# Rework of the kernel tail: evacuation of the running sum, folding into `t_ps`, accumulation of the last block, and the semaphore counts around them

A Trainium2 kernel in Tile, reviewed for correctness before it was run.

## The reference

~~~python
import numpy as np
def setup_inputs():
    B, S, D = 8, 8192, 512
    return {
        "x": np.random.randn(B, S, D).astype(np.float32),
        "lengths": np.random.randint(16, S, size=(B,)).astype(np.int64),
        "w": np.random.randn(D, D).astype(np.float32),
    }
def reference(x, lengths, w):
    B, S, D = x.shape
    pos = np.arange(S)[None, :, None]
    mask = (pos < lengths[:, None, None]).astype(np.float32)
    masked = x * mask
    cs = np.cumsum(masked, axis=1)
    midpoints = (lengths // 2).clip(0)
    b_idx = np.arange(B)
    mid_features = cs[b_idx, midpoints, :]
    return np.matmul(mid_features[:, None, :], w).squeeze(1).astype(np.float32)
import numpy as _np_drawn
_drawn = setup_inputs
def setup_inputs():
    _np_drawn.random.seed(118111574)
    return _drawn()
~~~

## The kernel before

This version passed the check below.

~~~python
from contextlib import ExitStack
import concourse.bass as bass
import concourse.tile as tile
from concourse import mybir
from concourse._compat import with_exitstack
F32 = mybir.dt.float32
I32 = mybir.dt.int32
BF16 = mybir.dt.bfloat16
ALU = mybir.AluOpType
ds = bass.ds
P = 128
@with_exitstack
def kernel_body(
    ctx: ExitStack,
    tc: tile.TileContext,
    x: bass.AP,
    lengths: bass.AP,
    w: bass.AP,
    out: bass.AP,
):
    nc = tc.nc
    ctx.enter_context(nc.allow_non_contiguous_dma(reason="lengths"))
    B, S, D = x.shape
    G = 4
    BLK = P * G
    NB = S // 2 // BLK
    NP = 5
    KC = D // P
    PARTS = [(256, 0, 2, 4), (128, 1, 4, 4), (64, 3, 4, 2)]
    WT = B + G * B
    xf = x.rearrange("b s d -> (b s) d")
    lens_words = lengths.tensor.reshape([B]).bitcast(I32).ap().rearrange("(o t) -> o t", o=1)
    ctx.enter_context(
        tc.tile_critical(sync_engine=mybir.EngineType.Pool, no_gpsimd_drain=True)
    )
    def sb(name, shape, dt=F32):
        return ctx.enter_context(nc.sbuf_tensor(name, shape, dt))
    def ps(name, shape):
        return ctx.enter_context(nc.psum_tensor(name, shape, F32))
    def sem(name):
        return tc.alloc_semaphore(name)
    xt = sb("xt", [P, 2, NP, G, D])
    last = sb("last", [P, G, D])
    rem = sb("rem", [P, 2, G, D])
    wt = sb("wt", [P, KC, D])
    lens1 = sb("lens1", [1, 2 * B], I32)
    n_i = sb("n_i", [1, B], I32)
    n_f = sb("n_f", [1, B])
    cut = sb("cut", [1, 1])
    blk_i = sb("blk_i", [1, B + 1], I32)
    ones = sb("ones", [1, P])
    cnt = sb("cnt", [P, B], I32)
    cap = sb("cap", [P, B, G], I32)
    pid = sb("pid", [P, 1], I32)
    m4 = sb("m4", [P, 1], I32)
    sh = sb("sh", [P, 1], I32)
    bits = sb("bits", [P, G], I32)
    thr_i = sb("thr_i", [P, 2], I32)
    thr = sb("thr", [P, G], I32)
    idle = sb("idle", [P, D], BF16)
    table = sb("table", [P, B * (WT + 1)])
    cur = sb("cur", [P, 2, WT])
    zero = sb("zero", [1, P])
    fold_i = sb("fold_i", [P, B], I32)
    fold = sb("fold", [P, B])
    s_sb = sb("s_sb", [P, D])
    t_sb = sb("t_sb", [P, KC, 32])
    o_sb = [sb(f"o_sb{h}", [B, D // 2]) for h in range(2)]
    s_ps = ps("s_ps", [P, D])
    t_ps = ps("t_ps", [P, D])
    o_ps = ps("o_ps", [P, D])
    n_ps = ps("n_ps", [P, D])
    idle_ps = ps("idle_ps", [P, D])
    s_full = [[sem(f"full{q}_{k}") for k in range(NP)] for q in range(2)]
    s_rem = [sem(f"rem{q}") for q in range(2)]
    s_cur = [sem(f"cur{q}") for q in range(2)]
    s_last = [sem(f"last{h}") for h in range(2)]
    s_zero = [sem(f"zero{q}") for q in range(2)]
    s_w, s_len1, s_go, s_out = sem("w"), sem("len1"), sem("go"), sem("out")
    s_pool, s_dve, s_pe = sem("pool"), sem("dve"), sem("pe")
    s_act, s_sum = sem("act"), sem("sum")
    def take(eng, s, n):
        eng.wait_ge(s, n).then_inc(s, -n)
    class Pairs:
        def __init__(self, eng, ready, count):
            self.eng = eng
            self.raw = [eng.alloc_register(f"n_{eng.engine.name}_{i}") for i in range(4)]
            self.t = eng.alloc_register(f"t_{eng.engine.name}")
            self.at = eng.alloc_register(f"pair_{eng.engine.name}")
            eng.reg_mov(self.at, 0)
            eng.wait_ge(ready, count)
            eng.load(self.raw, lens1[:, :4])
        def rows(self, q):
            n = self.raw[2 * q]
            self.eng.reg_alu(self.t, n, 1, ALU.logical_shift_right)
            self.eng.reg_alu(self.t, self.t, 1, ALU.add)
            self.eng.reg_alu(n, self.t, n, ALU.min)
            return n
        def step(self):
            alu, top = self.eng.reg_alu, 2 * B - 4
            alu(self.at, self.at, 4, ALU.add)
            alu(self.at, self.at, top, ALU.min)
            self.eng.load(self.raw, lens1[:, ds(self.eng.snap(self.at, min_val=0, max_val=top), 4)])
    def whole_blocks(eng, n, most, body, k=0):
        if k < most:
            with eng.If_cmp(n, BLK * (k + 1), "IS_GE"):
                body(k)
                whole_blocks(eng, n, most, body, k + 1)
    DVE_SEL, DVE_N, DVE_BLK, DVE_MASK = 1, 5, 10, 31
    DVE_LAST = DVE_MASK + 6
    nc.sync.dma_start(out=lens1[:], in_=lens_words).then_inc(s_len1, 16)
    nc.scalar.dma_start(out=wt[:], in_=w.rearrange("(p kc) d -> p kc d", kc=KC)).then_inc(s_w, 16)
    nc.sync.dma_start(
        out=xt[:, 0, 0], in_=xf[:BLK].rearrange("(p g) d -> p g d", g=G)
    ).then_inc(s_full[0][0], 16)
    block = nc.Block(no_gpsimd_drain=True)
    block.__enter__()
    def rows(eng, at, base, offset, count):
        eng.reg_alu(at, base, offset, ALU.add)
        return xf[ds(eng.snap(at), count)]
    @block.sync
    def _(sp):
        alu = sp.reg_alu
        base, at = sp.alloc_register("sp_base"), sp.alloc_register("sp_at")
        sp.reg_mov(base, 0)
        items = sp.alloc_register("sp_items")
        sp.reg_mov(items, 1)
        until = [[sp.alloc_register(f"until{q}_{k}") for k in range(NP)] for q in range(2)]
        for u in until[0] + until[1]:
            sp.reg_mov(u, 1)
        has_last, last_at = sp.alloc_register("has_last"), sp.alloc_register("last_at")
        sp.reg_mov(has_last, 0)
        sp.reg_mov(last_at, 0)
        least = sp.alloc_register("sp_least")
        sp.reg_mov(least, BLK)
        ns = Pairs(sp, s_len1, 16)
        sp.sem_inc(s_go, 1)
        with sp.Fori(0, B // 2):
            for q in range(2):
                n = ns.rows(q)
                alu(items, items, 1, ALU.add)
                if q == 0:
                    alu(n, n, least, ALU.max)
                    sp.reg_mov(least, 0)
                else:
                    with sp.If_cmp(ns.at, 2 * B - 4, "IS_GE"):
                        alu(has_last, n, 9, ALU.logical_shift_right)
                        alu(has_last, has_last, 1, ALU.min)
                        alu(last_at, has_last, 9, ALU.logical_shift_left)
                        alu(n, n, last_at, ALU.subtract)
                        alu(last_at, n, ~(BLK - 1), ALU.bitwise_and)
                        alu(last_at, last_at, base, ALU.add)
                def load(k):
                    sp.dma_start(
                        out=xt[:, q, k % NP],
                        in_=rows(sp, at, base, k * BLK, BLK).rearrange("(p g) d -> p g d", g=G),
                    ).then_inc(s_full[q][k % NP], 16)
                def load_block(k):
                    sp.wait_ge(s_sum, until[q][k % NP])
                    alu(items, items, 1, ALU.add)
                    sp.reg_mov(until[q][k % NP], items)
                    if (q, k) == (0, 0):
                        with sp.If_cmp(ns.at, 1, "IS_GE"):
                            load(k)
                    else:
                        load(k)
                whole_blocks(sp, n, NB, load_block)
                alu(base, base, S, ALU.add)
            ns.step()
        with sp.If_cmp(has_last, 1, "IS_GE"):
            from_rows = rows(sp, at, last_at, 0, BLK).rearrange("(p g) d -> p g d", g=G)
            for h in range(2):
                sp.dma_start(
                    out=last[:, 2 * h:2 * h + 2], in_=from_rows[:, 2 * h:2 * h + 2]
                ).then_inc(s_last[h], 16)
        sp.wait_ge(s_dve, DVE_LAST)
        sp.dma_start(out=out[:, :D // 2], in_=o_sb[0][:]).then_inc(s_out, 16)
    @block.scalar
    def _(act):
        alu = act.reg_alu
        base, at = act.alloc_register("act_base"), act.alloc_register("act_at")
        act.reg_mov(base, 0)
        items = act.alloc_register("act_items")
        act.reg_mov(items, 1)
        until = [act.alloc_register(f"until_rem{q}") for q in range(2)]
        for u in until:
            act.reg_mov(u, 1)
        least = act.alloc_register("act_least")
        act.reg_mov(least, 1)
        act.memzero(rem[:, 0]).then_inc(s_zero[0], 1)
        ns = Pairs(act, s_go, 1)
        t = ns.t
        with act.Fori(0, B // 2):
            for q in range(2):
                n = ns.rows(q)
                act.wait_ge(s_zero[q], 1)
                act.wait_ge(s_sum, until[q])
                alu(items, items, 1, ALU.add)
                alu(until[q], items, 1, ALU.max)
                alu(t, n, 9, ALU.logical_shift_right)
                if q == 0:
                    alu(t, t, least, ALU.max)
                    act.reg_mov(least, 0)
                alu(items, items, t, ALU.add)
                for count, start, step, g in PARTS:
                    alu(t, n, count, ALU.bitwise_and)
                    with act.If_cmp(t, 1, "IS_GE"):
                        alu(t, n, ~(2 * count - 1), ALU.bitwise_and)
                        act.dma_start(
                            out=rem[start::step, q, :g],
                            in_=rows(act, at, base, t, count).rearrange("(p g) d -> p g d", g=g),
                        ).then_inc(s_rem[q], 16)
                    with act.Else():
                        act.sem_inc(s_rem[q], 16)
                alu(at, n, ~63, ALU.bitwise_and)
                alu(at, at, base, ALU.add)
                alu(t, n, 63, ALU.bitwise_and)
                def load_last(count):
                    to = rem[3::4, q, 2:] if count > 32 else rem[3:4 * count:4, q, 2:3]
                    act.dma_start(
                        out=to,
                        in_=xf[ds(act.snap(at), count)].rearrange("(g p) d -> p g d", g=to.shape[1]),
                    ).then_inc(s_rem[q], 16)
                with act.If_cmp(t, 33, "IS_GE"):
                    load_last(64)
                with act.Else():
                    with act.If_cmp(t, 17, "IS_GE"):
                        load_last(32)
                    with act.Else():
                        with act.If_cmp(t, 1, "IS_GE"):
                            load_last(16)
                        with act.Else():
                            act.sem_inc(s_rem[q], 16)
                alu(base, base, S, ALU.add)
            ns.step()
        act.wait_ge(s_pe, B + 5)
        for j in range(2):
            copy = act.copy(out=o_sb[1][:, j * P:(j + 1) * P], in_=o_ps[64 + 32 * j:64 + 32 * j + B, :P])
        copy.then_inc(s_act, 1)
        act.wait_ge(s_act, 1)
        act.dma_start(out=out[:, D // 2:], in_=o_sb[1][:]).then_inc(s_out, 16)
    @block.gpsimd
    def _(pool):
        pool.sem_inc(s_sum, 1)
        pool.iota(pid[:], pattern=[[0, 1]], base=0, channel_multiplier=1)
        pool.iota(thr_i[:], pattern=[[P, 2]], base=0, channel_multiplier=1)
        pool.iota(fold_i[:], pattern=[[-1, B]], base=128, channel_multiplier=1).then_inc(s_pool, 1)
        pool.memset(idle[:], 1.0).then_inc(s_pool, 1)
        pool.wait_ge(s_dve, DVE_BLK)
        pool.memset(rem[:, 1], 0.0).then_inc(s_zero[1], 1)
    @block.vector
    def _(dve):
        done = 0
        def step(do, *args, **kw):
            nonlocal done
            if done:
                dve.wait_ge(s_dve, done)
            do(*args, **kw).then_inc(s_dve, 1)
            done += 1
        step(dve.memset, zero[:], 0.0)
        assert done == DVE_SEL
        step(dve.memset, ones[:], 1.0)
        dve.wait_ge(s_len1, 16)
        step(dve.tensor_scalar, out=n_i[:], in0=lens1[:, ::2], scalar1=1, scalar2=None,
             op0=ALU.logical_shift_right)
        step(dve.tensor_scalar, out=n_i[:], in0=n_i[:], scalar1=1, scalar2=None, op0=ALU.add)
        step(dve.tensor_tensor, out=n_f[:], in0=n_i[:], in1=lens1[:, ::2], op=ALU.min)
        assert done == DVE_N, done
        step(dve.tensor_copy, out=blk_i[:, :B], in_=n_f[:])
        step(dve.tensor_scalar, out=blk_i[:, :1], in0=n_f[:, :1], scalar1=BLK, scalar2=None, op0=ALU.max)
        step(dve.tensor_scalar, out=cut[:], in0=n_f[:, B - 1:], scalar1=BLK, scalar2=None, op0=ALU.is_ge)
        step(dve.tensor_copy, out=blk_i[:, B:], in_=cut[:])
        step(dve.scalar_tensor_tensor, out=blk_i[:, B - 1:B], in0=cut[:], scalar=float(-BLK),
             in1=n_f[:, B - 1:], op0=ALU.mult, op1=ALU.add)
        assert done == DVE_BLK, done
        step(dve.memset, table[:], 0.0)
        tab = table[:].rearrange("p (b q) -> p b q", b=B)
        step(dve.memset, tab[:, :, 0:1], 1.0)
        step(dve.memset, t_ps[:, :P], 0.0)
        step(dve.memset, bits[:], 256)
        step(dve.memset, thr[:], 0)
        dve.wait_ge(s_pool, 1)
        step(dve.tensor_scalar, out=m4[:], in0=pid[:], scalar1=3, scalar2=None, op0=ALU.bitwise_and)
        step(dve.tensor_scalar, out=pid[:], in0=pid[:], scalar1=1, scalar2=None, op0=ALU.bitwise_and)
        step(dve.tensor_scalar, out=sh[:], in0=m4[:], scalar1=1, scalar2=None, op0=ALU.is_gt)
        step(dve.tensor_scalar, out=sh[:], in0=sh[:], scalar1=1, scalar2=None, op0=ALU.add)
        step(dve.tensor_tensor, out=sh[:], in0=sh[:], in1=pid[:], op=ALU.mult)
        step(dve.tensor_tensor, out=bits[:], in0=bits[:], in1=sh[:].to_broadcast((P, G)),
             op=ALU.logical_shift_right)
        step(dve.tensor_scalar, out=m4[:], in0=m4[:], scalar1=3, scalar2=None, op0=ALU.is_equal)
        step(dve.tensor_tensor, out=bits[:, 2:], in0=bits[:, 2:], in1=m4[:].to_broadcast((P, 2)),
             op=ALU.subtract)
        step(dve.tensor_scalar, out=thr_i[:], in0=thr_i[:], scalar1=2, scalar2=None,
             op0=ALU.logical_shift_right)
        step(dve.tensor_tensor, out=thr[:, 2:], in0=thr_i[:], in1=m4[:].to_broadcast((P, 2)),
             op=ALU.mult)
        step(dve.tensor_scalar, out=fold_i[:], in0=fold_i[:], scalar1=31, scalar2=None,
             op0=ALU.bitwise_and)
        step(dve.tensor_scalar, out=fold[:], in0=fold_i[:], scalar1=0, scalar2=None,
             op0=ALU.is_equal)
        dve.wait_ge(s_pe, 1)
        step(dve.tensor_copy, out=cnt[:], in_=n_ps[:, :B])
        step(dve.tensor_scalar, out=table[:, :1], in0=cnt[:, :1], scalar1=BLK, scalar2=None,
             op0=ALU.is_ge)
        step(dve.tensor_tensor, out=cap[:], in0=cnt[:].unsqueeze(2).to_broadcast((P, B, G)),
             in1=bits[:].unsqueeze(1).to_broadcast((P, B, G)), op=ALU.bitwise_and)
        step(dve.tensor_tensor, out=tab[:, :, B:B + G * B:B], in0=cap[:],
             in1=thr[:].unsqueeze(1).to_broadcast((P, B, G)), op=ALU.is_gt)
        assert done == DVE_MASK, done
        for b in range(B):
            if b == 0:
                dve.wait_ge(s_dve, done)
            if b >= 2:
                dve.wait_ge(s_pe, b + 1)
            dve.tensor_copy(out=cur[:, b % 2], in_=table[:, b * WT:(b + 1) * WT]).then_inc(s_cur[b % 2], 1)
        n = [dve.alloc_register(f"n_dve_{b}") for b in range(B)]
        dve.load(n, blk_i[:, :B])
        total, due = dve.alloc_register("total"), dve.alloc_register("due")
        dve.reg_mov(total, B + 1)
        for r in n:
            dve.reg_alu(r, r, 9, ALU.logical_shift_right)
            dve.reg_alu(total, total, r, ALU.add)
        dve.reg_alu(due, total, B + 1, ALU.max)
        dve.wait_ge(s_sum, due)
        for h in range(2):
            step(dve.tensor_copy, out=s_sb[:, 2 * P * h:2 * P * (h + 1)], in_=s_ps[:, 2 * P * h:2 * P * (h + 1)])
        dve.wait_ge(s_pe, B + 3)
        for h in range(2):
            step(dve.transpose, out=t_sb[:, 2 * h:2 * h + 2].rearrange("p k c -> p (k c)"),
                 in_=t_ps[:, :P].rearrange("p (c k) -> p k c", k=KC)[:, 2 * h:2 * h + 2])
        assert done == DVE_LAST - 2
        dve.wait_ge(s_pe, B + 5)
        for j in range(2):
            step(dve.tensor_copy, out=o_sb[0][:, j * P:(j + 1) * P], in_=o_ps[32 * j:32 * j + B, :P])
    @block.tensor
    def _(pe):
        def add(j, weights, rows):
            return pe.matmul(s_ps[32 * j:32 * j + B], lhsT=weights, rhs=rows,
                             start=False, stop=False, skip_group_check=True,
                             tile_position=(0, 32 * j))
        def keep_busy():
            for _ in range(2):
                pe.matmul(idle_ps[:], lhsT=idle[:, :P], rhs=idle[:], start=True, stop=True)
        def add_column(j, weights, row, **kw):
            return pe.matmul(t_ps[32 * j:32 * j + B, :P], lhsT=weights, rhs=row[:, P * j:P * (j + 1)],
                             stop=False, skip_group_check=True, tile_position=(0, 32 * j), **kw)
        with pe.Fori(0, 2) as i:
            with pe.If(i >= 1):
                pe.wait_ge(s_dve, DVE_SEL)
                pe.matmul(s_ps[:], lhsT=zero[:], rhs=zero[:, :1].to_broadcast((1, D)), start=True,
                          stop=False, skip_group_check=True)
                pe.wait_ge(s_dve, DVE_N)
                pe.matmul(n_ps[:, :B], lhsT=ones[:], rhs=n_f[:], start=True, stop=True).then_inc(s_pe, 1)
                pe.wait_ge(s_pool, 2)
                pe.wait_ge(s_dve, DVE_BLK)
                ns = [pe.alloc_register(f"n_pe_{b}") for b in range(B + 1)]
                pe.load(ns, blk_i[:])
                pe.wait_ge(s_dve, DVE_MASK)
                with pe.Fori(0, B // 2):
                    for q in range(2):
                        keep_busy()
                        take(pe, s_cur[q], 1)
                        take(pe, s_rem[q], 16 * (len(PARTS) + 1))
                        for j in range(G):
                            mm = add(j, cur[:, q, B + j * B:2 * B + j * B], rem[:, q, j])
                            if j == 0:
                                mm.then_inc(s_pe, 1)
                        mm.then_inc(s_sum, 1)
                        n = ns[q]
                        def add_block(k):
                            if k:
                                keep_busy()
                            take(pe, s_full[q][k], 16)
                            for j in range(G):
                                mm = add(j, cur[:, q, :B], xt[:, q, k, j])
                            mm.then_inc(s_sum, 1)
                        with pe.Fori(0, -(-NB // NP)):
                            whole_blocks(pe, n, NP, add_block)
                            pe.reg_alu(n, n, NP * BLK, ALU.subtract)
                            pe.reg_alu(n, n, 0, ALU.max)
                    for to, of in zip(ns[:B], ns[2:B]):
                        pe.reg_mov(to, of)
                keep_busy()
                for j in range(4):
                    if j % 2 == 0:
                        pe.wait_ge(s_dve, DVE_MASK + 1 + j // 2)
                    mm = add_column(j, fold[:], s_sb, start=True)
                mm.then_inc(s_pe, 1)
                with pe.If_cmp(ns[B], 1, "IS_GE"):
                    keep_busy()
                    for g in range(G):
                        if g % 2 == 0:
                            pe.wait_ge(s_last[g // 2], 16)
                        for j in range(4):
                            mm = add_column(j, cur[:, 1, :B], last[:, g], start=False)
                    mm.then_inc(s_pe, 1)
                with pe.Else():
                    pe.sem_inc(s_pe, 1)
                pe.wait_ge(s_w, 16)
                for kc in range(KC):
                    if kc % 2 == 0:
                        pe.wait_ge(s_dve, DVE_MASK + 3 + kc // 2)
                    for j in range(4):
                        mm = pe.matmul(o_ps[32 * j:32 * j + B, :P], lhsT=t_sb[:, kc, :B],
                                       rhs=wt[:, kc, j * P:(j + 1) * P],
                                       start=(kc == 0), stop=(kc == KC - 1), tile_position=(0, 32 * j))
                    if kc % 2:
                        mm.then_inc(s_pe, 1)
    block.__exit__(None, None, None)
    nc.sync.wait_ge(s_out, 32)
_INS = ['x', 'lengths', 'w']
_OUTS = [((8, 512), 'float32')]
def kernel(**inputs):
    import numpy as _np
    import concourse.bacc as _bacc
    import concourse.tile as _tile
    from concourse import mybir as _mybir
    from concourse.bass_utils import run_bass_kernel_spmd as _run
    nc = _bacc.Bacc("TRN2", target_bir_lowering=False, num_devices=1)
    arrays, args = {}, []
    for name in _INS:
        a = _np.ascontiguousarray(inputs[name])
        if a.dtype.kind in "iu":
            a = a.astype(_np.int64)
        arrays[f"in_{name}_dram"] = a
        args.append(nc.dram_tensor(f"in_{name}_dram", a.shape, _mybir.dt.from_np(a.dtype), kind="ExternalInput").ap())
    for i, (shape, dtype) in enumerate(_OUTS):
        dt = _mybir.dt.from_np(_np.dtype(dtype))
        args.append(nc.dram_tensor(f"out_{i}_dram", shape, dt, kind="ExternalOutput").ap())
    with _tile.TileContext(nc) as tc:
        kernel_body(tc, *args)
    r = _run(nc, [arrays], core_ids=[0])
    got = tuple(r.results[0][f"out_{i}_dram"] for i in range(len(_OUTS)))
    return got[0]
~~~

## The change

The change shortens the serial tail after the last block. The running sum in `s_ps` is copied out by two engines, VectorE taking the first 256 columns and ScalarE the rest, and both are released by a one-element matmul that increments `s_pe`. This replaces VectorE's register arithmetic on `s_sum`. TensorE fills the wait by adding half of the last block into `t_ps` before the fold, and every matmul into `t_ps` accumulates onto the zeros that VectorE wrote at the start.

~~~diff
--- before.py
+++ after.py
@@ -106,9 +106,9 @@
             with eng.If_cmp(n, BLK * (k + 1), "IS_GE"):
                 body(k)
                 whole_blocks(eng, n, most, body, k + 1)
     DVE_SEL, DVE_N, DVE_BLK, DVE_MASK = 1, 5, 10, 31
-    DVE_LAST = DVE_MASK + 6
+    DVE_LAST = DVE_MASK + 5
     nc.sync.dma_start(out=lens1[:], in_=lens_words).then_inc(s_len1, 16)
     nc.scalar.dma_start(out=wt[:], in_=w.rearrange("(p kc) d -> p kc d", kc=KC)).then_inc(s_w, 16)
     nc.sync.dma_start(
         out=xt[:, 0, 0], in_=xf[:BLK].rearrange("(p g) d -> p g d", g=G)
@@ -232,13 +232,15 @@
                         with act.Else():
                             act.sem_inc(s_rem[q], 16)
                 alu(base, base, S, ALU.add)
             ns.step()
+        act.wait_ge(s_pe, B + 2)
+        act.copy(out=s_sb[:, 2 * P:], in_=s_ps[:, 2 * P:]).then_inc(s_act, 1)
         act.wait_ge(s_pe, B + 5)
         for j in range(2):
             copy = act.copy(out=o_sb[1][:, j * P:(j + 1) * P], in_=o_ps[64 + 32 * j:64 + 32 * j + B, :P])
         copy.then_inc(s_act, 1)
-        act.wait_ge(s_act, 1)
+        act.wait_ge(s_act, 2)
         act.dma_start(out=out[:, D // 2:], in_=o_sb[1][:]).then_inc(s_out, 16)
     @block.gpsimd
     def _(pool):
         pool.sem_inc(s_sum, 1)
@@ -312,19 +314,10 @@
                 dve.wait_ge(s_dve, done)
             if b >= 2:
                 dve.wait_ge(s_pe, b + 1)
             dve.tensor_copy(out=cur[:, b % 2], in_=table[:, b * WT:(b + 1) * WT]).then_inc(s_cur[b % 2], 1)
-        n = [dve.alloc_register(f"n_dve_{b}") for b in range(B)]
-        dve.load(n, blk_i[:, :B])
-        total, due = dve.alloc_register("total"), dve.alloc_register("due")
-        dve.reg_mov(total, B + 1)
-        for r in n:
-            dve.reg_alu(r, r, 9, ALU.logical_shift_right)
-            dve.reg_alu(total, total, r, ALU.add)
-        dve.reg_alu(due, total, B + 1, ALU.max)
-        dve.wait_ge(s_sum, due)
-        for h in range(2):
-            step(dve.tensor_copy, out=s_sb[:, 2 * P * h:2 * P * (h + 1)], in_=s_ps[:, 2 * P * h:2 * P * (h + 1)])
+        dve.wait_ge(s_pe, B + 2)
+        step(dve.tensor_copy, out=s_sb[:, :2 * P], in_=s_ps[:, :2 * P])
         dve.wait_ge(s_pe, B + 3)
         for h in range(2):
             step(dve.transpose, out=t_sb[:, 2 * h:2 * h + 2].rearrange("p k c -> p (k c)"),
                  in_=t_ps[:, :P].rearrange("p (c k) -> p k c", k=KC)[:, 2 * h:2 * h + 2])
@@ -340,11 +333,11 @@
                              tile_position=(0, 32 * j))
         def keep_busy():
             for _ in range(2):
                 pe.matmul(idle_ps[:], lhsT=idle[:, :P], rhs=idle[:], start=True, stop=True)
-        def add_column(j, weights, row, **kw):
+        def add_column(j, weights, row):
             return pe.matmul(t_ps[32 * j:32 * j + B, :P], lhsT=weights, rhs=row[:, P * j:P * (j + 1)],
-                             stop=False, skip_group_check=True, tile_position=(0, 32 * j), **kw)
+                             start=False, stop=False, skip_group_check=True, tile_position=(0, 32 * j))
         with pe.Fori(0, 2) as i:
             with pe.If(i >= 1):
                 pe.wait_ge(s_dve, DVE_SEL)
                 pe.matmul(s_ps[:], lhsT=zero[:], rhs=zero[:, :1].to_broadcast((1, D)), start=True,
@@ -379,28 +372,34 @@
                             pe.reg_alu(n, n, NP * BLK, ALU.subtract)
                             pe.reg_alu(n, n, 0, ALU.max)
                     for to, of in zip(ns[:B], ns[2:B]):
                         pe.reg_mov(to, of)
-                keep_busy()
+                pe.matmul(idle_ps[:1, :1], lhsT=idle[:, :1], rhs=idle[:, :1], start=True,
+                          stop=True).then_inc(s_pe, 1)
+                def add_last(h):
+                    pe.wait_ge(s_last[h], 16)
+                    for g in range(2 * h, 2 * h + 2):
+                        for j in range(4):
+                            mm = add_column(j, cur[:, 1, :B], last[:, g])
+                    return mm
+                with pe.If_cmp(ns[B], 1, "IS_GE"):
+                    add_last(0)
                 for j in range(4):
-                    if j % 2 == 0:
-                        pe.wait_ge(s_dve, DVE_MASK + 1 + j // 2)
-                    mm = add_column(j, fold[:], s_sb, start=True)
-                mm.then_inc(s_pe, 1)
+                    if j == 0:
+                        pe.wait_ge(s_dve, DVE_MASK + 1)
+                    if j == 2:
+                        pe.wait_ge(s_act, 1)
+                    mm = add_column(j, fold[:], s_sb)
                 with pe.If_cmp(ns[B], 1, "IS_GE"):
-                    keep_busy()
-                    for g in range(G):
-                        if g % 2 == 0:
-                            pe.wait_ge(s_last[g // 2], 16)
-                        for j in range(4):
-                            mm = add_column(j, cur[:, 1, :B], last[:, g], start=False)
+                    mm = add_last(1)
                     mm.then_inc(s_pe, 1)
                 with pe.Else():
-                    pe.sem_inc(s_pe, 1)
+                    pe.matmul(idle_ps[:1, :1], lhsT=idle[:, :1], rhs=idle[:, :1], start=True,
+                              stop=True).then_inc(s_pe, 1)
                 pe.wait_ge(s_w, 16)
                 for kc in range(KC):
                     if kc % 2 == 0:
-                        pe.wait_ge(s_dve, DVE_MASK + 3 + kc // 2)
+                        pe.wait_ge(s_dve, DVE_MASK + 2 + kc // 2)
                     for j in range(4):
                         mm = pe.matmul(o_ps[32 * j:32 * j + B, :P], lhsT=t_sb[:, kc, :B],
                                        rhs=wt[:, kc, j * P:(j + 1) * P],
                                        start=(kc == 0), stop=(kc == KC - 1), tile_position=(0, 32 * j))
~~~

## The check

The check is the build for the chip, then a run in the instruction-level simulator with its race detector on. The run must end, and the outputs must be finite and agree with the reference within bounds. The ways it can end:

A. it passes
B. a data race: two accesses to the same memory (SBUF, PSUM or DRAM) that nothing orders, a PSUM bank conflict among them
C. a semaphore race: a wait that different increments can meet, or an increment or clear that is not ordered with a wait and can change what the wait sees
D. deadlock or hang: instructions wait on each other for ever, whether the build finds the cycle, the simulator stops, or the run times out
E. NaN or inf turns up in an output or on the way
F. wrong values: finite, but they differ from the reference by more than the check allows
G. a read of memory that was never written or still holds another tile's data, or an access out of bounds
H. the build refuses the kernel: no space, an operand or instruction that the hardware rules do not allow, or a check of the builder such as low-precision accumulation
I. the chip stops the program with an error

## The review, before the run

**Two engines evacuating `s_ps` (least trusted).** `s_ps` is `[128, 512]` fp32, which is 2 KiB per partition and so exactly one PSUM bank.
- ScalarE runs `act.wait_ge(s_pe, B + 2)` and then `act.copy(out=s_sb[:, 2 * P:], in_=s_ps[:, 2 * P:])`.
- VectorE runs `dve.wait_ge(s_pe, B + 2)` and then copies `s_ps[:, :2 * P]`.

Both are released by the same increment to 10, and no semaphore runs between them. Both cover all 128 partitions, hence all four quadrants of that bank.

The columns are disjoint, so no byte is shared. The Trainium skill's page "PSUM — Partial Sum Buffer" nevertheless says two engines may not touch one bank and quadrant at once. It includes a ScalarE read against a VectorE read, and disjoint columns.

By the cycle formulas in "VectorE: DVE Perf Modes", the copies last about (172+256)/1.2 = 357 ns and (120+256)/0.96 = 392 ns. They start together, so they overlap almost fully.

The old code had VectorE copy both halves in sequence. The only other ScalarE/VectorE sharing is `o_ps`. There ScalarE reads partitions from 64 and 96 while VectorE reads from 0 and 32, which are different quadrants. The new pair has no such separation. What remains open is whether the detector counts read against read.

**`s_pe` counts.** The `n_ps` matmul gives 1 and the eight items bring it to 9. The new one-element matmul gives 10, either branch of the second `If_cmp` gives 11, and `kc` 1 and 3 give 12 and 13. The waits are B+2 = 10, B+3 = 11 and B+5 = 13, so they match. The one-element matmul follows every write to `s_ps` on TensorE. Matmuls complete in order, and the old `cur` reuse already relied on that.

**`s_dve` counts.** The masks end at 31, the half copy is 32, the transposes are 33 and 34, and the output copies are 35 and 36. `DVE_LAST` is 36, and `assert done == DVE_LAST - 2` holds at 34. TensorE waits for 32 before the fold, then `DVE_MASK + 2 + kc // 2` gives 33 and 34. These match.

**`s_act` counts.** The evacuation gives 1 and the output copy gives 2. TensorE's `pe.wait_ge(s_act, 1)` comes before fold columns j=2,3, which read exactly the ScalarE half of `s_sb`. The second increment needs `s_pe` at 13, so it cannot meet the first wait. The output DMA waits for 2. Safe.

**`t_ps` without `start=True`.** VectorE zeroes `t_ps[:, :P]` on all partitions before `s_dve` reaches 31, and TensorE waits for `DVE_MASK`. The same PSUM page allows a zero memset with no first-matmul flag on trn2: adding to zero and overwriting agree. Partitions 8–31 of each quadrant stay zero for the transpose. `skip_group_check=True` is kept.

**Last block.** `add_last(0)` and `add_last(1)` wait on separate semaphores, each raised once by 16. `ns[B]` is not touched by the register shift, and SP's `has_last` tests the same condition. `cur[:, 1]` still holds item 7, whose unit column is 7. SP issues these loads before its wait on `DVE_LAST`, so there is no cycle.

**Else branch.** The one-element matmul follows the fold on TensorE, so `s_pe` at 11 also covers the fold. `idle` is filled before TensorE passes `s_pool` 2.

**Uninitialised data.** The zero matmul writes all of `s_ps`, so both copies read finite values. The two copies together fill all of `s_sb`.

**Shapes and numerics.** A 1×1 bf16 matmul into fp32 PSUM is legal. Summation order changes only in fp32. While the `s_ps` copies run, TensorE writes `t_ps`, which is another bank.

Everything counted closes except the unordered pair on the `s_ps` bank.

Chances: A 0.34, B 0.57, C 0.02, D 0.02, E 0.01, F 0.02, G 0.01, H 0.01, I 0.00.

Forecast: B

## The result

The version failed with a data race.

~~~text
PsumBankConflict: PSUM bank conflict (core 0): DVE READ(s_ps) and the earlier Activation READ(s_ps) both use PSUM bank 0, partitions 0-31, and nothing orders them: the earlier instruction is Activation instruction #16 and engine DVE is only synchronized with Activation instructions through #2. Two engines may not access one 2048-byte PSUM bank within the same 32-partition quadrant at the same time, reads included and whether or not their bytes overlap (here partitions 0-127 on Activation and 0-127 on DVE): the bank is one single-ported RAM per partition and the hardware does not arbitrate. On trn2 the NEFF runs to completion and NRT reports TRAINIUM_NC_ERROR_TYPE_PSUM_COLLISION (NRT_EXEC_COMPLETED_WITH_ERR, code 1004), a colliding read can return corrupted data and a colliding Activation or DVE write is mostly dropped; measured for every pairing of a PE write, an Activation read or write and a DVE read or write in one block, clean across quadrants and across banks. Order the two with a semaphore wait, or put them on different banks. (neuron-cc's scheduler fences such pairs, in a pass concourse does not run; Tile serializes the accesses to each PSUM bank.)
Prior Instruction I-469 : ACT TensorCopy wait:S[pe]>=10 out=[dt.float32@s_sb_set+256:[[512, 128], [1, 256]]] in=[dt.float32@s_ps_set+256:[[512, 128], [1, 256]]]  update:S[act]++1
Current Instruction I-567 : DVE TensorCopy wait:S[dve]>=31 out=[dt.float32@s_sb_set:[[512, 128], [1, 256]]] in=[dt.float32@s_ps_set:[[512, 128], [1, 256]]]  update:S[dve]++1
~~~

## The repair

A later version passed the same check. Against the failing version:

~~~diff
--- before.py
+++ after.py
@@ -107,7 +107,7 @@
                 body(k)
                 whole_blocks(eng, n, most, body, k + 1)
     DVE_SEL, DVE_N, DVE_BLK, DVE_MASK = 1, 5, 10, 31
-    DVE_LAST = DVE_MASK + 5
+    DVE_LAST = DVE_MASK + 6
     nc.sync.dma_start(out=lens1[:], in_=lens_words).then_inc(s_len1, 16)
     nc.scalar.dma_start(out=wt[:], in_=w.rearrange("(p kc) d -> p kc d", kc=KC)).then_inc(s_w, 16)
     nc.sync.dma_start(
@@ -233,13 +233,11 @@
                             act.sem_inc(s_rem[q], 16)
                 alu(base, base, S, ALU.add)
             ns.step()
-        act.wait_ge(s_pe, B + 2)
-        act.copy(out=s_sb[:, 2 * P:], in_=s_ps[:, 2 * P:]).then_inc(s_act, 1)
         act.wait_ge(s_pe, B + 5)
         for j in range(2):
             copy = act.copy(out=o_sb[1][:, j * P:(j + 1) * P], in_=o_ps[64 + 32 * j:64 + 32 * j + B, :P])
         copy.then_inc(s_act, 1)
-        act.wait_ge(s_act, 2)
+        act.wait_ge(s_act, 1)
         act.dma_start(out=out[:, D // 2:], in_=o_sb[1][:]).then_inc(s_out, 16)
     @block.gpsimd
     def _(pool):
@@ -316,7 +314,8 @@
                 dve.wait_ge(s_pe, b + 1)
             dve.tensor_copy(out=cur[:, b % 2], in_=table[:, b * WT:(b + 1) * WT]).then_inc(s_cur[b % 2], 1)
         dve.wait_ge(s_pe, B + 2)
-        step(dve.tensor_copy, out=s_sb[:, :2 * P], in_=s_ps[:, :2 * P])
+        for h in range(2):
+            step(dve.tensor_copy, out=s_sb[:, 2 * P * h:2 * P * (h + 1)], in_=s_ps[:, 2 * P * h:2 * P * (h + 1)])
         dve.wait_ge(s_pe, B + 3)
         for h in range(2):
             step(dve.transpose, out=t_sb[:, 2 * h:2 * h + 2].rearrange("p k c -> p (k c)"),
@@ -384,10 +383,8 @@
                 with pe.If_cmp(ns[B], 1, "IS_GE"):
                     add_last(0)
                 for j in range(4):
-                    if j == 0:
-                        pe.wait_ge(s_dve, DVE_MASK + 1)
-                    if j == 2:
-                        pe.wait_ge(s_act, 1)
+                    if j % 2 == 0:
+                        pe.wait_ge(s_dve, DVE_MASK + 1 + j // 2)
                     mm = add_column(j, fold[:], s_sb)
                 with pe.If_cmp(ns[B], 1, "IS_GE"):
                     mm = add_last(1)
@@ -398,7 +395,7 @@
                 pe.wait_ge(s_w, 16)
                 for kc in range(KC):
                     if kc % 2 == 0:
-                        pe.wait_ge(s_dve, DVE_MASK + 2 + kc // 2)
+                        pe.wait_ge(s_dve, DVE_MASK + 3 + kc // 2)
                     for j in range(4):
                         mm = pe.matmul(o_ps[32 * j:32 * j + B, :P], lhsT=t_sb[:, kc, :B],
                                        rhs=wt[:, kc, j * P:(j + 1) * P],
~~~

## Which parts matter

Each of these was run through the same check:

- only the part of the repair at lines 110 to 110 (from `DVE_LAST = DVE_MASK + 5`) of the failing version: was refused by the build ("AssertionError:  /   line 430, in kernel: kernel_body(tc, *args) /   line 253, in kernel_body: @block.vector")
- only the part of the repair at lines 236 to 237 (from `act.wait_ge(s_pe, B + 2)`) of the failing version: deadlocked ("DeadlockException: Deadlock detected! / simulate(): machine quiescent with 15 timeline(s) still parked — deadlock: /   core 0 I-306: parked on SemWait { wait: SyncWait { sync_type: semaphore, id: 123, ant_name: Some("dve"), wait_mode: sem_ge_imm, wait_value: Some(36), wait_reg: None }, receive_overhead_ns: 0 }")
- only the part of the repair at lines 319 to 319 (from `step(dve.tensor_copy, out=s_sb[:, :2 * P], in_=s_ps[:, :2 * P])`) of the failing version: was refused by the build ("AssertionError:  /   line 431, in kernel: kernel_body(tc, *args) /   line 253, in kernel_body: @block.vector")
- the repair without its part at lines 110 to 110 (from `DVE_LAST = DVE_MASK + 5`) of the failing version: was refused by the build ("AssertionError:  /   line 427, in kernel: kernel_body(tc, *args) /   line 251, in kernel_body: @block.vector")
- the repair without its part at lines 242 to 242 (from `act.wait_ge(s_act, 2)`) of the failing version: deadlocked ("DeadlockException: Deadlock detected! / simulate(): machine quiescent with 5 timeline(s) still parked — deadlock: /   core 0 I-472: parked on SemWait { wait: SyncWait { sync_type: semaphore, id: 125, ant_name: Some("act"), wait_mode: sem_ge_imm, wait_value: Some(2), wait_reg: None }, receive_overhead_ns: 4 }")
- the repair without its part at lines 319 to 319 (from `step(dve.tensor_copy, out=s_sb[:, :2 * P], in_=s_ps[:, :2 * P])`) of the failing version: was refused by the build ("AssertionError:  /   line 426, in kernel: kernel_body(tc, *args) /   line 251, in kernel_body: @block.vector")

## Why

**The fault.** Two lines read `s_ps` on different engines with nothing between them. On ScalarE, `act.wait_ge(s_pe, B + 2)` is followed by `act.copy(out=s_sb[:, 2 * P:], in_=s_ps[:, 2 * P:])`. On VectorE, `dve.wait_ge(s_pe, B + 2)` is followed by the copy of `s_ps[:, :2 * P]`.

`s_ps` is `[P, D]` fp32, so 512 × 4 = 2048 bytes per partition, exactly one bank. The split is by column and both reads span partitions 0-127, so they meet in all four quadrants of that bank.

**How the message arises.** `s_pe` reaches 10 as follows: 1 from the `n_ps` matmul, 8 from the items, 1 from the one-element matmul. That increment releases both engines, and each is thereby ordered after TensorE's writes. It does not order them against each other.

The first meeting of the two engines after it is indirect: TensorE waits for `DVE_MASK + 1` and then for `s_act` at 1, both after the copies. So when VectorE's copy runs, the tool finds "engine DVE is only synchronized with Activation instructions through #2", while the ScalarE read is #16. The columns are disjoint and both accesses are reads; the message says neither matters.

**What the repair removes.** Deleting the ScalarE wait and copy takes ScalarE off `s_ps`. The loop `for h in range(2):` gives both halves to VectorE. This cures the fault: after `s_pe` is 10, one engine alone touches that bank.

The other repair lines make the counts fit:
- `s_dve`: copies 32 and 33, transposes 34 and 35, outputs 36 and 37. Hence `DVE_LAST = DVE_MASK + 6`, fold waits at 32 and 33, and `DVE_MASK + 3 + kc // 2` for 34 and 35.
- `s_act`: one increment remains, so the output DMA waits for 1.

**What the part runs show.** None of the three parts that were run alone is enough.
- Changing only `DVE_LAST`, changing only the VectorE copy, or leaving either out was refused by the build. In each, `assert done == DVE_LAST - 2` compares 34 with 35 or 35 with 34.
- Deleting only the ScalarE pair deadlocked. In code order, TensorE's `pe.wait_ge(s_act, 1)` comes before its last increments of `s_pe`. ScalarE's `act.wait_ge(s_pe, B + 5)` comes before its only remaining increment of `s_act`. TensorE therefore waits for ScalarE's increment, and ScalarE waits for `s_pe` to reach 13, which TensorE has yet to raise. The wait the tool printed, `dve` at 36, has the value of SP's wait on `DVE_LAST`, a consequence.
- Leaving `act.wait_ge(s_act, 2)` in the repair deadlocked. In ScalarE's order the only increment comes first, giving 1, and the wait for 2 is never met.

The TensorE wait changes were not run apart. By the counts, keeping `DVE_MASK + 2 + kc // 2` would release the `t_sb` reads at 33 and 34, one step before each transpose completes (not run).

**Unrelated lines.** The repair keeps the release on `s_pe`, the one-element matmuls, `start=False` into `t_ps` and the split `add_last`, and it passes.

**Not settled.** A smaller repair could keep the split and order the copies: replace ScalarE's `act.wait_ge(s_pe, B + 2)` by `act.wait_ge(s_dve, DVE_MASK + 1)` (not run). Which form is faster is not shown.

## On a chip

Yes, harm is to be expected. The Trainium skill's page "PSUM — Partial Sum Buffer" reports that overlapping ScalarE and VectorE reads of one bank and quadrant raised `PSUM_COLLISION` on every measured execute, disjoint columns included, with status 1004 and mostly wrong data for the readers; there each engine issued 16 back-to-back accesses, and smaller reads lost less. The tool message also names code 1004 and says a colliding read can return corrupted data; this kernel was not run on a chip, and that its two copies overlap in time is inferred from their common release.

## The review in hindsight

The review was right and named the pair the tool reported. The deciding step was to size `s_ps` at exactly one bank, note "Both are released by the same increment to 10, and no semaphore runs between them", and apply the rule by bank and quadrant instead of by byte. The contrast with `o_ps`, where the two engines read different quadrants, was sound; that sharing remains in the version that passed.

The duration estimates were not needed for the forecast. The estimates of 357 and 392 ns bear on harm to a chip, but the tool's report is worded in terms of ordering: "nothing orders them". The shared bank and quadrants with no semaphore edge were enough.

The review left 0.34 on a pass; the doubt it names is "What remains open is whether the detector counts read against read". The cited page already included reads against reads, so the doubt concerned only the checker.

Its counts for `s_pe`, `s_dve` and `s_act` agree with the code. Its clearance of the `t_ps` accumulation and the last-block split fits the passing version, which keeps both.

## What to carry to other kernels

When work on a PSUM tensor is split between ScalarE and VectorE, compare bank and 32-partition quadrant, not columns: unordered accesses to disjoint columns of one bank and quadrant still conflict, and so do two reads. Two engines released by the same semaphore value are not ordered against each other by that release, so look for a wait that joins them. When a step then moves from one engine to another, recount every later wait on both engines' semaphores; here, each partial change that was run was refused by the build or deadlocked.
